# A change to a kernel

A Trainium2 kernel in raw Bass. Each change is traced through the code before it is run; then its result is given, and at the end why.

## The inputs

From the reference program:

~~~python
D_MODEL = 1024
BATCH = 1
SEQ = 512
DEPTH = 2
CHUNK = 64
EPS = 1e-6
GLA_HEADS = 4
GLA_DK = 64
GLA_DV = 128
GLA_GATE_RANK = 16
GLA_GATE_TAU = 16.0
GLA_QK = GLA_HEADS * GLA_DK
GLA_V = GLA_HEADS * GLA_DV
GDN_HEADS = 4
GDN_DK = 128
GDN_DV = 128
GDN_CONV = 4
GDN_QK = GDN_HEADS * GDN_DK
GDN_V = GDN_HEADS * GDN_DV
GDN_QKV = 2 * GDN_QK + GDN_V
AB_SPLITS = [GLA_QK, GLA_QK, GLA_V, GLA_GATE_RANK, GLA_V, GDN_QKV, GDN_HEADS, GDN_HEADS, GDN_V]
AB_IN = sum(AB_SPLITS)
AB_MIX = GLA_V + GDN_V
SWA_Q_HEADS = 16
SWA_KV_HEADS = 4
SWA_GROUP = SWA_Q_HEADS // SWA_KV_HEADS
SWA_HEAD_DIM = 64
WINDOW = 128
WIN_CHUNKS = WINDOW // CHUNK
ROPE_THETA = 10000.0
SWA_SPLITS = [SWA_Q_HEADS * SWA_HEAD_DIM, SWA_KV_HEADS * SWA_HEAD_DIM, SWA_KV_HEADS * SWA_HEAD_DIM]
SWA_IN = sum(SWA_SPLITS)
SWA_OUT = SWA_Q_HEADS * SWA_HEAD_DIM
N_EXPERTS = 16
N_GROUPS = 4
EXPERTS_PER_GROUP = N_EXPERTS // N_GROUPS
TOPK_GROUPS = 1
TOP_K = 2
D_EXPERT = 512
N_EVEN = (DEPTH + 1) // 2
~~~

The reference program's inputs, by name, type and shape:

~~~text
x: float32 [1, 512, 1024]
c: float32 [1, 1024]
positions: int32 [1, 512]
router_w: float32 [1024, 16]
router_bias: float32 [16]
ada_w: float32 [2, 1024, 6144]
ada_b: float32 [2, 6144]
norm_mix: float32 [2, 1024]
norm_ffn: float32 [2, 1024]
ab_w_in: float32 [1, 1024, 3608]
gla_gate_w2: float32 [1, 16, 256]
gla_gate_b: float32 [1, 256]
gla_norm: float32 [1, 128]
gdn_conv: float32 [1, 4, 1536]
gdn_a_log: float32 [1, 4]
gdn_dt_bias: float32 [1, 4]
gdn_norm: float32 [1, 128]
ab_w_out: float32 [1, 1024, 1024]
swa_w_in: float32 [1, 1024, 1536]
swa_q_norm: float32 [1, 64]
swa_k_norm: float32 [1, 64]
swa_sinks: float32 [1, 16]
swa_w_out: float32 [1, 1024, 1024]
moe_w_gate: float32 [2, 16, 1024, 512]
moe_w_up: float32 [2, 16, 1024, 512]
moe_w_down: float32 [2, 16, 512, 1024]
~~~

## The kernel

This version passes the check below. Parts that the changes do not touch are left out, as marked.

~~~python
import itertools
from contextlib import ExitStack
import concourse.bass as bass
import numpy as np
from concourse import mybir
P = 128
SEQ, D = 512, 1024
TT = SEQ // P
KD = D // P
CHUNK = 64
EPS = 1e-6
HEADS = 4
# ... lines 13 to 17 left out
SLOTS = 128
# ... lines 19 to 21 left out
MAXOVER = (2 * SEQ - 1) // SLOTS
# ... lines 23 to 78 left out
class Steps:
    def __init__(self, sem, names, credit=0):
        self.sem, self.names, self.n, self.credit, self.k = sem, list(names), len(names), credit, 0
    def at(self, t, name):
        return (t + self.credit) * self.n + self.names.index(name) + 1
    def one(self, name):
        assert self.names[self.k % self.n] == name, (self.names[self.k % self.n], name)
        self.k += 1
        return 1
def build_block(nc, a, out):
    ctx = ExitStack()
    with ctx:
        def sem(name):
            return ctx.enter_context(nc.semaphore(name))
# ... lines 93 to 152 left out
        a_log = carve("par", HEADS)
        dt_bias = carve("par", HEADS)
        ident_r = carve("par", P, rounded=True)
        gain_col, shift_col, scale_col = (carve("par", KD) for _ in range(3))
        ss = carve("par", TT)
        var = carve("par", TT)
        rstd = carve("par", TT)
        nt1 = carve("par", TT)
        table_out = carve("par", TT)
        const_in = sem("const_in")
        early_in = sem("early_in")
        cond_in = sem("cond_in")
        params_in = sem("params_in")
        x_in = sem("x_in")
        x_again = sem("x_again")
        small_in = sem("small_in")
        gains_in = [sem(f"gains_in{l}") for l in range(2)]
        bias_in = sem("bias_in")
        chunk_in = [sem(f"chunk_in{s}") for s in range(RING)]
        chunk_used = sem("chunk_used")
        phase_done = sem("phase_done")
        out_written = sem("out_written")
        cond_dve = Steps(sem("cond_dve"), ["e1", "rec", "silu"])
        FIRST_DVE = Steps(sem("first_mod_dve"), ["rep"] + [f"k{k}{i}" for i in range(4) for k in range(4)])
        FIRST_PE = Steps(sem("first_mod_pe"), [f"m{i}" for i in range(4)])
        FIRST_EV = Steps(sem("first_mod_ev"), [f"m{i}" for i in range(4)])
        SIDE_DVE = Steps(sem("side_dve"), [f"k{k}" for k in range(KD)])
        MOD_PE = [Steps(sem(f"mod_pe{n}"), [f"r{r}" for r in range(8)]) for n in range(0, 3, 2)]
# ... lines 181 to 187 stand in the diff
        RN_DVE_EV = Steps(sem("row_norm_ev_dve"), ["ev"])
        side_in = [sem(f"side_in{b}") for b in range(3)]
        side_bias = sem("side_bias")
        side_out = sem("side_out")
        pad_ready = sem("pad_ready")
        sums_in = [sem(f"sums_in{n}") for n in range(3)]
        Q_ACT = Steps(sem("quarter_act"), ["high"])
        Q_DVE = Steps(sem("quarter_dve"), ["low"])
        Q_PE = Steps(sem("quarter_pe"), ["used"])
        cond_act = Steps(sem("cond_act"), ["exp"])
        amod_dve = Steps(sem("amod_dve"), ["a1", "a20", "a21"])
        norm_pool = Steps(sem("norm_pool"), ["h1", "h3"])
        norm_act = Steps(sem("norm_act"), ["ss0", "ss1", "ss2", "ss3", "root", "ev0", "ev1", "ev2", "ev3"])
        norm_dve = Steps(sem("norm_dve"), ["var", "n1", "n2", "n3", "rstd"] + [f"hx{t}" for t in range(TT)] + ["h0", "h2", "ev0", "ev1", "ev2", "ev3"])
        TN_ACT = Steps(sem("tile_norm_act"), ["ss", "root"])
        TN_ACT_EV = Steps(sem("tile_norm_ev_act"), ["ev"])
        TN_DVE = Steps(sem("tile_norm_dve"), ["var", "n1", "n2", "n3", "rstd", "hx", "h"])
        TN_DVE_EV = Steps(sem("tile_norm_ev_dve"), ["ev"])
        TN_PE = Steps(sem("tile_norm_pe"), ["lo", "hi"])
        norm_pe = Steps(sem("norm_pe"), [f"{n}{t}" for t in range(TT) for n in ("lo", "hi")])
        proj_pe = Steps(sem("proj_pe"), ["job"])
        proj_act = Steps(sem("proj_act"), ["ev"])
        proj_dve = Steps(sem("proj_dve"), ["ev"])
        conv_dve = Steps(sem("conv_dve"), ["t0", "t1", "t2", "t3"])
        conv_act = Steps(sem("conv_act"), ["silu", "sq"])
        conv_pe = Steps(sem("conv_pe"), ["ss"])
        init_dve = sem("init_dve")
        GATE_PE = Steps(sem("gla_gate_pe"), ["gaT", "z", "cums"])
# ... lines 216 to 223 left out
        GLN_DVE = Steps(sem("gla_norm_dve"), ["var", "n1", "n2", "n3", "rstd", "on0", "on1", "on2", "on3"])
# ... lines 225 to 238 left out
        GDN_DVE = Steps(sem("gdn_dve"), ["vn0", "s0", "vn1", "s1", "zg", "var", "n1", "n2", "n3", "rstd", "on"])
        GDN_ACT = Steps(sem("gdn_act"), ["ss", "rs"])
# ... lines 241 to 247 left out
        QK_ACT = Steps(sem("qk_act"), ["sq", "root"])
        QT_ACT = Steps(sem("qt_act"), ["q", "k"])
        QK_DVE = Steps(sem("qk_dve"), ["ss", "var", "n1", "n2", "n3", "rstd", "a", "b", "c", "rope"])
# ... lines 251 to 297 left out
        CMB_DVE = Steps(sem("combine_dve"), [f"{n}{t}" for t in range(TT) for n in ("y", "x")])
# ... lines 299 to 359 left out
        at, lev_at, xx, pm = (spare[:, 2048 * n:2048 * n + 2048].rearrange("p (t a b) -> p t a b", t=TT, a=HEADS) for n in range(4))
# ... lines 361 to 543 left out
        def _(sp):
# ... lines 545 to 608 left out
            def experts(l):
# ... lines 610 to 625 left out
                n_over = sp.value_load(ovl_i[0:1, 8:9], min_val=0, max_val=MAXOVER)
                with sp.If(n_over > 0):
                    with sp.Fori(0, MAXOVER) as j:
                        with sp.If(n_over > j):
# ... lines 630 to 666 left out
        def _(pool):
# ... lines 668 to 683 left out
            def experts(l):
# ... lines 685 to 694 left out
                    else:
                        pool.wait_ge(ME_ACT[l].sem, ME_ACT[l].at(0, f"y{e}"))
                        scaled(e % 2).then_inc(G.sem, G.one(f"m{e}"))
                        pool.wait_ge(G.sem, G.at(0, f"m{e}"))
                    scatter(l, e % 2, dest_i[:, e:e + 1], y_out[e % 2])
                def over_gather(j):
                    pool.wait_ge(OV_DVE[l].sem, OV_DVE[l].at(j, "idx"))
                    if j == 0:
                        pool.wait_ge(S.sem, S.at(0, f"t{NE - 2}"))
                    else:
                        pool.wait_ge(OV_PE[l].sem, OV_PE[l].at(j - 1, "t"))
                    gather(l, 0, row_over[:], over_xg[l])
                def over_put(j):
                    pool.wait_ge(OV_DVE[l].sem, OV_DVE[l].at(j, "y"))
                    scatter(l, 0, dest_over[:], over_y[l])
                    pool.wait_ge(over_y[l], 16 * j + 16)
                    pool.sem_inc(O.sem, O.one("out"))
                for e in range(2, NE):
                    pool.wait_ge(S.sem, S.at(0, f"t{e - 2}"))
                    gather(l, e % 2, row_i[:, e:e + 1], xg_in[e % 2])
                    if e >= 4:
                        put(e - 4)
                pool.wait_ge(RT_DVE.sem, RT_DVE.at(l, "ovl"))
                n_over = pool.value_load(ovl_i[0:1, 8:9], min_val=0, max_val=MAXOVER)
                O = OV_POOL[l]
                with pool.If(n_over > 0):
                    over_gather(0)
                for e in range(NE - 4, NE):
# ... lines 723 to 732 stand in the diff
            def norm_shift():
                pool.wait_ge(FIRST_EV.sem, FIRST_EV.at(0, "m3"))
                for t in (1, 3):
                    pool.wait_ge(norm_dve.sem, norm_dve.at(0, f"hx{t}"))
                    nc.gpsimd.tensor_tensor(h[:, t], h[:, t], mod[:, 0:D], ALU.add).then_inc(norm_pool.sem, norm_pool.one(f"h{t}"))
            nc.gpsimd.dma_start(mod[0:1, 0:2048], a["ada_b"][0:1, 0:2048]).then_inc(bias_in, 16)
            pool.wait_ge(chunk_in[0], 16)
            nc.gpsimd.dma_start(gain1, bc(a["norm_mix"][0])).then_inc(gains_in[0], 16)
            param(w2aug[0:RANK, :], a["gla_gate_w2"][0])
            param(w2aug[RANK:RANK + 1, :], a["gla_gate_b"][0:1])
            param(conv_w.rearrange("p c k -> p (c k)"), a["conv_cols"])
            param(gla_gain, bc(a["gla_norm"][0]))
            param(gdn_gain, bc(a["gdn_norm"][0]))
            param(q_gain, bc(a["swa_q_norm"][0]))
            param(k_gain, bc(a["swa_k_norm"][0]))
            param(sink, bc(a["swa_sinks"][0]))
            param(router_w, a["router_w"].rearrange("(p k) e -> p k e", p=P))
            param(router_b, bc(a["router_bias"]))
            param(a_log, bc(a["gdn_a_log"][0]))
            param(dt_bias, bc(a["gdn_dt_bias"][0]))
            param(pos_i[:], a["pos_cols"])
            param(gain_col, a["gain_cols"])
            nc.gpsimd.memset(side_pad, 0.0).then_inc(pad_ready, 1)
            norm_shift()
            pool.wait_ge(phase_done, 3 * 2)
            nc.gpsimd.dma_start(gain2, bc(a["norm_ffn"][0])).then_inc(gains_in[0], 16)
            experts(0)
            pool.wait_ge(moe_done, 1)
# ... lines 761 to 766 left out
        def _(pe):
            mm = nc.tensor.matmul
            def turn(dst, src, k=P):
                return nc.tensor.transpose(dst, src, ident[0:k, 0:k])
            def used(ins):
                ins.then_inc(chunk_used, 1)
            def parts_mm(out, a, w, start, stop):
                mm(out, a[1], w[0], start=start, stop=False)
                mm(out, a[0], w[0], start=False, stop=False)
                return mm(out, a[0], w[1], start=False, stop=stop)
            def first_mod():
                pe.wait_ge(FIRST_DVE.sem, FIRST_DVE.at(0, "rep"))
                for i, n in enumerate(FIRST):
                    pe.wait_ge(chunk_in[i], 16)
                    for k in range(4):
                        mm(bank(i), cond_rep[:, k], slot(i)[:, 4 + k], start=(k == 0), stop=False)
                    if i == 0:
                        pe.wait_ge(bias_in, 16)
                        pe.wait_ge(const_in, 16)
                    mm(bank(i), cst("ones")[0:1, :], mod[0:1, 512 * n:512 * n + 512], start=False, stop=False)
                    pe.wait_ge(FIRST_DVE.sem, FIRST_DVE.at(0, f"k3{i}"))
                    mm(bank(i), cst("ones"), part[i], start=False, stop=True).then_inc(FIRST_PE.sem, FIRST_PE.one(f"m{i}"))
            def mod_sums(l, lo, hi):
                S, banks = MOD_PE[l], MOD_BANKS[l]
                for r in range(lo, hi):
                    if r >= len(banks):
                        pe.wait_ge(MOD_ACT[l].sem, MOD_ACT[l].at(0, f"r{r - len(banks)}"))
                    mm(bank(banks[r % len(banks)]), cst("ones"), mod[:, 2048 + 512 * r:2048 + 512 * r + 512], start=True, stop=True
                       ).then_inc(S.sem, S.one(f"r{r}"))
            def mod_columns():
                pe.wait_ge(sums_in[1], 16)
                for k in range(2 * KD):
# ... lines 799 to 805 stand in the diff
                for k in range(KD):
                    ins = turn(bank(4 + 2 * (t % 2) + k // 4)[:, cols(k % 4)], h[:, t, cols(k)])
                ins.then_inc(RN_PE.sem, RN_PE.one("turned"))
            def norm():
                for t in range(TT):
                    if t % 2:
                        pe.wait_ge(norm_pool.sem, norm_pool.at(0, f"h{t}"))
                    else:
                        pe.wait_ge(norm_dve.sem, norm_dve.at(0, f"h{t}"))
                    if t >= 2:
                        pe.wait_ge(norm_act.sem, norm_act.at(0, f"ev{t - 2}"))
                        pe.wait_ge(norm_dve.sem, norm_dve.at(0, f"ev{t - 2}"))
                    for half, name in enumerate(("lo", "hi")):
                        for k in range(4):
                            kk = 4 * half + k
                            ins = turn(bank(4 + 2 * (t % 2) + half)[:, cols(k)], h[:, t, kk * P:kk * P + P])
                        ins.then_inc(norm_pe.sem, norm_pe.one(f"{name}{t}"))
            def project_ab():
                pe.wait_ge(norm_act.sem, norm_act.at(0, "ev3"))
                pe.wait_ge(norm_dve.sem, norm_dve.at(0, "ev3"))
                def sums(ct):
                    pe.wait_ge(conv_act.sem, conv_act.at(ct, "sq"))
                    for t in range(TT):
                        ins = mm(bank(5, TT, 8)[:, t, ct:ct + 1], conv_sq[:, ct % 2, cols(t)], cst("ones", 0, 1),
                                 start=True, stop=True)
                    ins.then_inc(conv_pe.sem, conv_pe.one("ss"))
                for n in range(8):
                    kind = AB_KIND[n]
                    for q in range(4):
# ... lines 835 to 1206 left out
            def experts(l):
# ... lines 1208 to 1244 left out
                def over_turn(j):
                    pe.wait_ge(over_xg[l], 16 * j + 16)
                    turn_rows(0).then_inc(O.sem, O.one("t"))
                def over_block(j):
                    pe.wait_ge(OV.sem, OV.at(j, "xl"))
                    if type(j) is int:
                        pe.wait_ge(SA.sem, SA.at(0, f"sg{NE - 1}"))
                    for w in range(2):
                        for half in range(2):
                            name = "gu"[w] + "ab"[half]
                            pe.wait_ge(OV.sem, OV.at(j, "l" + name))
                            gate_up(w, half, over_high(w, half), over_half(l, w, half, True)).then_inc(O.sem, O.one(name))
                    pe.wait_ge(OV.sem, OV.at(j, "he"))
                    turn_hidden().then_inc(O.sem, O.one("ht"))
                    pe.wait_ge(OV.sem, OV.at(j, "hl"))
                    if type(j) is int:
                        pe.wait_ge(SV.sem, SV.at(0, f"y{NE - 1}"))
                    else:
                        pe.wait_ge(OV.sem, OV.at(j - 1, "y"))
                    for half in range(2):
                        name = "d" + "ab"[half]
                        pe.wait_ge(OV.sem, OV.at(j, "l" + name))
                        down(half, over_high(2, half), over_half(l, 2, half, True)).then_inc(O.sem, O.one(name))
                turn_he(NE - 1)
                pe.wait_ge(RT_DVE.sem, RT_DVE.at(l, "ovl"))
                n_over = pe.value_load(ovl_i[0:1, 8:9], min_val=0, max_val=MAXOVER)
                with pe.If(n_over > 0):
                    over_turn(0)
# ... lines 1273 to 1282 stand in the diff
            project_ab()
            nc.tensor.drain().then_inc(phase_done, 1)
            pe.wait_ge(phase_done, 3 * 1)
            gla()
            nc.tensor.drain().then_inc(phase_done, 1)
            pe.wait_ge(phase_done, 3 * 2)
            gdn_pre()
            gdn_inverses()
            gdn_prep(0)
            gdn_solve(0)
            for t in range(TT):
                gdn(t)
            pe.wait_ge(sums_in[0], 16)
            mod_sums(0, 0, 4)
            turn_output_b(TT - 1)
            mod_sums(0, 4, 8)
            nc.tensor.drain().then_inc(phase_done, 1)
            pe.wait_ge(phase_done, 3 * 3)
            project_out(0)
            nc.tensor.drain().then_inc(phase_done, 1)
            router(0)
            experts(0)
            nc.tensor.drain().then_inc(experts_through, 1)
            nc.tensor.drain().then_inc(phase_done, 1)
            pe.wait_ge(phase_done, 3 * 5)
            mod_columns()
            project_swa()
            nc.tensor.drain().then_inc(phase_done, 1)
            pe.wait_ge(phase_done, 3 * 6)
# ... lines 1312 to 1315 left out
            nc.tensor.drain().then_inc(phase_done, 1)
            router(1)
            experts(1)
            nc.tensor.drain().then_inc(phase_done, 1)
        @block.scalar
        def _(act):
            def f(out, in_, fn=ACT.Copy, **kw):
                return nc.scalar.activation(out, in_, fn, **kw)
            tables = itertools.count()
            def table(fn):
                n = next(tables)
                r = slice(32 * (n // TT), 32 * (n // TT) + 1)
                f(table_out[r, n % TT:n % TT + 1], cst("ones", 0, 1)[r], fn)
            def high_part(qi):
                c, _, _ = split_chunks[qi // 4]
                if qi % 4 == 0:
                    act.wait_ge(chunk_in[c % RING], loaded(c))
                    if c == first[("ab", 0)] + 1:
                        act.wait_ge(small_in, 16)
                if qi >= 3:
                    act.wait_ge(*quarter_used(qi - 3))
                w, high, _ = quarter(qi)
                f(high, w).then_inc(Q_ACT.sem, Q_ACT.one("high"))
            def first_norm():
                act.wait_ge(x_in, 16)
                act.wait_ge(cond_dve.sem, cond_dve.at(0, "silu"))
                for t in range(TT):
                    if t:
                        act.wait_ge(norm_act.sem, norm_act.at(0, f"ss{t - 1}"))
# ... lines 1345 to 1358 stand in the diff
                for k in range(4):
                    ins = f(hT[:, k, cols(t)], bank(4 + 2 * (t % 2))[:, cols(k)], ACT.Identity, bias=shift_col[:, k:k + 1], scale=scale_col[:, k:k + 1])
                ins.then_inc(RN_ACT_EV.sem, RN_ACT_EV.one("ev"))
            def put_mod(l, lo, hi):
                S, banks = MOD_ACT[l], MOD_BANKS[l]
                for r in range(lo, hi):
                    act.wait_ge(MOD_PE[l].sem, MOD_PE[l].at(0, f"r{r}"))
                    f(mod[:, 2048 + 512 * r:2048 + 512 * r + 512], bank(banks[r % len(banks)])).then_inc(S.sem, S.one(f"r{r}"))
            def rope_turns():
                act.wait_ge(ROPE_DVE.sem, ROPE_DVE.at(0, "c"))
                f(sn, rr, ACT.Sin).then_inc(ROPE_ACT.sem, ROPE_ACT.one("sin"))
                f(cs, rc, ACT.Sin).then_inc(ROPE_ACT.sem, ROPE_ACT.one("cos"))
                act.wait_ge(ROPE_ACT.sem, ROPE_ACT.at(0, "cos"))
            def norm():
                for t in range(TT):
                    act.wait_ge(norm_pe.sem, norm_pe.at(0, f"lo{t}"))
                    act.wait_ge(norm_pe.sem, norm_pe.at(0, f"hi{t}"))
                    b = 4 + 2 * (t % 2)
                    f(hT_high[:, :, cols(t)], ps[:, b:b + 2].rearrange("p b (k n) -> p (b k) n", k=4)).then_inc(norm_act.sem, norm_act.one(f"ev{t}"))
            def expert_high(l, m, half):
                S, SA, q = ME_PE[l], ME_ACT[l], 2 * m + half
                if half == 0:
                    act.wait_ge(moe_in[m % MSLOTS], 16 * (m // MSLOTS + 1) + 16 * (3 * NE // MSLOTS) * l)
                if q >= MHIGHS:
                    act.wait_ge(S.sem, S.at(0, half_name((q - MHIGHS) // 2, (q - MHIGHS) % 2)))
                if q == MHIGHS - 1:
                    act.wait_ge(TN_DVE.sem, TN_DVE.at(TT * l + TT - 1, "h"))
                f(highs[q % MHIGHS], half_of(l, m, half)).then_inc(SA.sem, SA.one("h" + half_name(m, half)))
            def norm_tiles(l):
# ... lines 1388 to 1391 left out
                for t in range(TT):
# ... lines 1393 to 1400 left out
                    f(rstd[:, t:t + 1], var[:, t:t + 1], ACT.Abs_reciprocal_sqrt).then_inc(TN_ACT.sem, TN_ACT.one("root"))
# ... lines 1402 to 1406 left out
            def project_ab():
# ... lines 1408 to 1410 left out
                def conv(ct):
# ... lines 1412 to 1416 left out
                    f(conv_sq[:, ct % 2], qkvT[:, ct, 3:3 + SEQ], ACT.Square).then_inc(conv_act.sem, conv_act.one("sq"))
# ... lines 1418 to 1443 left out
            def gla():
# ... lines 1445 to 1448 left out
                f(gate_e, gate_a, ACT.Exp, scale=-1.0).then_inc(GATE_ACT.sem, GATE_ACT.one("e"))
# ... lines 1450 to 1452 left out
                f(eb_all, ps[:, 4:8, 0:256], ACT.Exp, scale=1.0 / 16).then_inc(GATE_ACT.sem, GATE_ACT.one("eb"))
                f(enb_all, ps[:, 4:8, 0:256], ACT.Exp, scale=-1.0 / 16).then_inc(GATE_ACT.sem, GATE_ACT.one("enb"))
                f(ekb_all, ps[:, 4:8, 256:512], ACT.Exp, scale=1.0 / 16).then_inc(GATE_ACT.sem, GATE_ACT.one("ekb"))
# ... lines 1456 to 1467 left out
            def gdn_pre():
                act.wait_ge(PRE_DVE.sem, PRE_DVE.at(0, "au"))
                f(pre_l, pre_a, ACT.Exp, scale=-1.0).then_inc(PRE_ACT.sem, PRE_ACT.one("e"))
# ... lines 1471 to 1502 left out
            def gdn(t):
# ... lines 1504 to 1515 left out
                f(sm_b[:, 2], sm_b[:, 1], ACT.Abs_reciprocal_sqrt).then_inc(GDN_ACT.sem, GDN_ACT.one("rs"))
                if t + 1 < TT:
                    table(ACT.Exp)
            def project_swa():
                for jj, (n, t) in enumerate(swa_jobs):
                    j = NJ + jj
                    if t == 0:
                        put_normed(n + 1)
# ... lines 1524 to 1531 left out
            def qk_stats(t):
# ... lines 1533 to 1537 left out
                f(sq2[:, QW:1280], pkv[:, t, 0:256], ACT.Square).then_inc(QK_ACT.sem, QK_ACT.one("sq"))
# ... lines 1539 to 1578 left out
            def experts(l):
# ... lines 1580 to 1602 left out
                f(r_e, bank(LOGIT_BANK, TT, NE), ACT.Exp, scale=-1.0).then_inc(RT_ACT.sem, RT_ACT.one("exp"))
# ... lines 1604 to 1621 left out
                act.wait_ge(RT_DVE.sem, RT_DVE.at(l, "ovl"))
                n_over = act.value_load(ovl_i[0:1, 8:9], min_val=0, max_val=MAXOVER)
                O, OP = OV_ACT[l], OV_PE[l]
                def split_high(w, half):
                    f(over_high(w, half), over_half(l, w, half)).then_inc(O.sem, O.one("h" + PART[w] + "ab"[half]))
                def over_first(j):
                    act.wait_ge(OP.sem, OP.at(j, "t"))
                    f(xT[:, 0], ps[:, X_BANK:X_BANK + 2].rearrange("p b (k n) -> p (b k) n", k=4)).then_inc(O.sem, O.one("xh"))
                    act.wait_ge(over_in[l][0], 16 * j + 16)
                    if type(j) is int:
                        act.wait_ge(S.sem, S.at(0, f"d{NE - 2}b"))
                    else:
                        act.wait_ge(OP.sem, OP.at(j - 1, "db"))
                    split_high(0, 0)
                    split_high(0, 1)
                    act.wait_ge(over_in[l][1], 16 * j + 16)
                    split_high(1, 0)
                def over_rest(j):
                    if type(j) is int:
                        act.wait_ge(S.sem, S.at(0, f"d{NE - 1}b"))
                        act.wait_ge(SV.sem, SV.at(0, f"he{NE - 1}"))
                    split_high(1, 1)
                    act.wait_ge(over_in[l][2], 16 * j + 16)
                    split_high(2, 0)
                    act.wait_ge(OP.sem, OP.at(j, "gb"))
                    f(sg, bank(GATE_BANK), ACT.Silu).then_inc(O.sem, O.one("sg"))
                    split_high(2, 1)
                    act.wait_ge(OP.sem, OP.at(j, "ht"))
                    f(heT[:, 0], bank(TURN_BANK, 4, P)).then_inc(O.sem, O.one("hh"))
# ... lines 1651 to 1660 stand in the diff
            f(junk_wide[:, 0:KD], cond, ACT.Exp, scale=-1.0).then_inc(cond_act.sem, cond_act.one("exp"))
            nc.scalar.dma_start(early_mod[:, 0:NEARLY], a["consts"][:, 0:NEARLY]).then_inc(early_in, 16)
            first_norm()
            norm()
            project_ab()
            nc.scalar.drain().then_inc(phase_done, 1)
            act.wait_ge(phase_done, 3 * 1)
            gla()
            nc.scalar.drain().then_inc(phase_done, 1)
            act.wait_ge(phase_done, 3 * 2)
            gdn_pre()
            gdn_inverses()
            gdn_prep(0)
            gdn_solve(0)
            for t in range(TT):
                gdn(t)
            put_mod(0, 0, 4)
            put_output_b(TT - 1)
            put_mod(0, 4, 8)
            act.drain().then_inc(phase_done, 1)
            act.wait_ge(phase_done, 3 * 3)
            norm_tiles(0)
            nc.scalar.drain().then_inc(phase_done, 1)
            experts(0)
            nc.scalar.drain().then_inc(phase_done, 1)
# ... lines 1686 to 1696 stand in the diff
            swa()
            nc.scalar.drain().then_inc(phase_done, 1)
            act.wait_ge(phase_done, 3 * 7)
            norm_tiles(1)
            nc.scalar.drain().then_inc(phase_done, 1)
            experts(1)
            nc.scalar.drain().then_inc(phase_done, 1)
        @block.vector
        def _(dve):
            v = nc.vector
            def newton(st, r, y, vr, t1, last="rstd"):
                v.tensor_tensor(t1, y, y, ALU.mult).then_inc(st.sem, st.one("n1"))
                dve.wait_ge(st.sem, st.at(r, "n1"))
                v.tensor_tensor(t1, t1, vr, ALU.mult).then_inc(st.sem, st.one("n2"))
                dve.wait_ge(st.sem, st.at(r, "n2"))
                v.tensor_scalar(t1, t1, -0.5, 1.5, ALU.mult, ALU.add).then_inc(st.sem, st.one("n3"))
                dve.wait_ge(st.sem, st.at(r, "n3"))
                v.tensor_tensor(y, y, t1, ALU.mult).then_inc(st.sem, st.one(last))
                dve.wait_ge(st.sem, st.at(r, last))
            def put_first(i):
                n = FIRST[i]
                dve.wait_ge(FIRST_PE.sem, FIRST_PE.at(0, f"m{i}"))
                v.tensor_copy(mod[:, 512 * n:512 * n + 512], bank(i)).then_inc(FIRST_EV.sem, FIRST_EV.one(f"m{i}"))
            def side(u):
                S, i, k = SIDE_DVE, u // KD, u % KD
                dve.wait_ge(side_in[u % 3], 16 * (u // 3 + 1))
                if k == 0:
                    dve.wait_ge(side_bias, 16 * i + 16)
# ... lines 1725 to 1774 left out
            def refine_rstd():
                dve.wait_ge(norm_act.sem, norm_act.at(0, "root"))
                newton(norm_dve, 0, rstd[:], var[:], nt1[:])
            def scaled_rows(t):
                return v.scalar_tensor_tensor(out=h[:, t], in0=x[:, t], scalar=rstd[:, t:t + 1], in1=mod[:, D:2 * D],
# ... lines 1780 to 1792 left out
            def mod_columns():
                dve.wait_ge(COL_PE.sem, COL_PE.at(0, "cols"))
                v.tensor_copy(shift_col, bank(3)[:, 0:KD]).then_inc(COL_DVE.sem, COL_DVE.one("shift"))
                v.scalar_tensor_tensor(out=scale_col, in0=bank(3)[:, KD:2 * KD], scalar=1.0, in1=gain_col,
                                       op0=ALU.add, op1=ALU.mult).then_inc(COL_DVE.sem, COL_DVE.one("scale"))
                dve.wait_ge(COL_DVE.sem, COL_DVE.at(0, "scale"))
            def row_root(t):
                c = slice(t, t + 1)
                dve.wait_ge(RN_ACT.sem, RN_ACT.at(t, "sq"))
                v.tensor_scalar(var[:, c], ss[:, c], 1.0 / D, EPS, ALU.mult, ALU.add).then_inc(RN_DVE.sem, RN_DVE.one("var"))
                dve.wait_ge(RN_DVE.sem, RN_DVE.at(t, "var"))
                dve.wait_ge(RN_ACT.sem, RN_ACT.at(t, "rs"))
                newton(RN_DVE, t, rstd[:, c], var[:, c], nt1[:, c])
            def put_normed(t):
                dve.wait_ge(RN_PE.sem, RN_PE.at(t, "turned"))
                for k in range(4, KD):
                    ins = v.tensor_scalar(hT[:, k, cols(t)], bank(5 + 2 * (t % 2))[:, cols(k - 4)], scale_col[:, k:k + 1], shift_col[:, k:k + 1],
                                          ALU.mult, ALU.add)
                ins.then_inc(RN_DVE_EV.sem, RN_DVE_EV.one("ev"))
# ... lines 1812 to 2025 left out
            def gdn(t):
# ... lines 2027 to 2054 left out
                head_norm(S, GDN_ACT, t, sm_b, bank(0), zg_b, on_b, "rs")
            def norm_tile(l, t):
                u = TT * l + t
                shift, scale = mod[:, 3 * D:4 * D], mod[:, 4 * D:5 * D]
# ... lines 2059 to 2063 left out
                newton(TN_DVE, u, rstd[:, c], var[:, c], nt1[:, c])
                v.scalar_tensor_tensor(out=hx_tmp, in0=x[:, t], scalar=rstd[:, c], in1=scale,
# ... lines 2066 to 2077 left out
            def combine(l, t):
                C = CMB_DVE
                dve.wait_ge(yt_in[t], 16 * (l + 1))
                v.tensor_tensor(x[:, t], x[:, t], yt[t][:, 0:D], ALU.add).then_inc(C.sem, C.one(f"y{t}"))
                dve.wait_ge(C.sem, C.at(l, f"y{t}"))
                v.tensor_tensor(x[:, t], x[:, t], yt[t][:, D:2 * D], ALU.add).then_inc(C.sem, C.one(f"x{t}"))
# ... lines 2084 to 2108 left out
            def project_swa():
                v.memset(kTz, 0.0).then_inc(init_dve, 1)
                dve.wait_ge(init_dve, 5)
                for jj, (n, t) in enumerate(swa_jobs):
                    j = NJ + jj
                    if t == 0:
                        put_normed(n + 1)
# ... lines 2116 to 2151 left out
            def qk_heads(t, early, late):
# ... lines 2153 to 2155 left out
                dve.wait_ge(QK_ACT.sem, QK_ACT.at(t, "sq"))
# ... lines 2157 to 2290 left out
                pick(0, bank(2)[:, 0:64]).then_inc(R.sem, R.one("at"))
                dve.wait_ge(R.sem, R.at(l, "at"))
# ... lines 2293 to 2340 left out
            def experts(l):
# ... lines 2342 to 2362 left out
                def over_index(j):
                    at_ = slice(16, 17) if type(j) is int else bass.ds(j + 16, 1)
                    e = dve.value_load(ovl_i[0:1, at_], min_val=0, max_val=3 * NE - 1)
                    if type(j) is not int:
                        dve.wait_ge(OV_POOL[l].sem, OV_POOL[l].at(j - 1, "out"))
                    v.tensor_copy(row_over[:], row_i[:, bass.ds(e + NE, 1)])
                    v.tensor_copy(dest_over[:], dest_i[:, bass.ds(e + NE, 1)])
                    v.tensor_copy(wov, wsl[:, bass.ds(e + NE, 1)]).then_inc(O.sem, O.one("idx"))
# ... lines 2371 to 2377 left out
                def over_first(j):
                    dve.wait_ge(OA.sem, OA.at(j, "xh"))
                    v.tensor_tensor(xT[:, 1], ps[:, X_BANK:X_BANK + 2].rearrange("p b (k n) -> p (b k) n", k=4), xT[:, 0].bitcast(F32),
                                    ALU.subtract).then_inc(O.sem, O.one("xl"))
                    split_low(j, 0, 0)
                    split_low(j, 0, 1)
                    split_low(j, 1, 0)
                def over_rest(j):
                    split_low(j, 1, 1)
                    split_low(j, 2, 0)
                    dve.wait_ge(OP.sem, OP.at(j, "ub"))
                    dve.wait_ge(OA.sem, OA.at(j, "sg"))
                    hidden_(wov[:, 0:1]).then_inc(O.sem, O.one("he"))
                    split_low(j, 2, 1)
                    dve.wait_ge(OA.sem, OA.at(j, "hh"))
                    v.tensor_tensor(heT[:, 1], bank(TURN_BANK, 4, P), heT[:, 0].bitcast(F32), ALU.subtract).then_inc(O.sem, O.one("hl"))
                    dve.wait_ge(OP.sem, OP.at(j, "db"))
                    if type(j) is int:
                        dve.wait_ge(y_out[0], 16 * (NE // 2) * (l + 1))
                    gated(0).then_inc(O.sem, O.one("y"))
                n_over = dve.value_load(ovl_i[0:1, 8:9], min_val=0, max_val=MAXOVER)
                with dve.If(n_over > 0):
                    over_index(0)
                x_low(0)
                for e in range(NE):
                    if e:
                        low_parts(e, 1)
                        hidden_low(e - 1)
                        low_parts(e - 1, 2)
                    if e + 1 < NE:
                        low_parts(e + 1, 0, (0, ))
                    hidden(e)
                    if e + 1 < NE:
                        x_low(e + 1)
                        low_parts(e + 1, 0, (1, ))
                low_parts(NE - 1, 2)
                hidden_low(NE - 1)
                with dve.If(n_over > 0):
                    over_first(0)
                dve.wait_ge(S.sem, S.at(0, f"d{NE - 1}b"))
                dve.wait_ge(y_out[(NE - 1) % 2], 16 * ((NE - 1) // 2) + 16 * (NE // 2) * l)
# ... lines 2419 to 2429 stand in the diff
            v.tensor_copy(ident_r, ident)
            dve.wait_ge(params_in, 16 * NPARAMS)
            dve.wait_ge(early_in, 16)
            project_ab()
            v.drain().then_inc(phase_done, 1)
            dve.wait_ge(phase_done, 3 * 1)
            v.memset(gaT[0:32, :], 1.0)
            for z_ in (kz, ku, at_g):
                v.memset(z_, 0.0)
            v.memset(st_g, 0.0).then_inc(init_dve, 1)
            dve.wait_ge(init_dve, 2)
            gla()
            v.drain().then_inc(phase_done, 1)
            dve.wait_ge(phase_done, 3 * 2)
            v.memset(vn, 0.0)
            v.memset(st_b, 0.0).then_inc(init_dve, 1)
            dve.wait_ge(init_dve, 3)
            gdn_pre()
            gdn_inverses()
            v.memset(ku_b, 0.0).then_inc(init_dve, 1)
            gdn_rep(0)
            gdn_prep_decays(0)
            dve.wait_ge(init_dve, 4)
            gdn_prep_products(0)
            gdn_prep_solve(0)
            gdn_u(0)
            gdn_rep(1)
            for t in range(TT):
                gdn(t)
            v.drain().then_inc(phase_done, 1)
            dve.wait_ge(phase_done, 3 * 3)
            project_out(0)
            v.drain().then_inc(phase_done, 1)
            experts(0)
# ... lines 2464 to 2478 stand in the diff
            dve.wait_ge(phase_done, 3 * 6)
            swa()
            v.drain().then_inc(phase_done, 1)
            dve.wait_ge(phase_done, 3 * 7)
            project_out(1)
            v.drain().then_inc(phase_done, 1)
            experts(1)
            for t in range(TT):
                combine(1, t)
            v.drain().then_inc(phase_done, 1)
def laid_out(inputs):
    r = {k: np.ascontiguousarray(v) for k, v in inputs.items()}
    r["c_cols"] = np.ascontiguousarray(r.pop("c").reshape(KD, P).T)
    r["conv_cols"] = np.ascontiguousarray(r.pop("gdn_conv").reshape(4, 12, P).transpose(2, 1, 0).reshape(P, 48))
    r["pos_cols"] = np.ascontiguousarray(r.pop("positions").reshape(TT, P).T)
    r["gain_cols"] = np.ascontiguousarray(r["norm_mix"][1].reshape(KD, P).T)
    r["consts"] = constants()
    return r
def kernel(**inputs):
    import concourse.bacc as bacc
    from concourse.bass_utils import run_bass_kernel_spmd
    nc = bacc.Bacc("TRN2", target_bir_lowering=False, num_devices=1)
    arrays, a = {}, {}
    for name, v in laid_out(inputs).items():
        arrays[f"in_{name}_dram"] = v
        a[name] = nc.dram_tensor(f"in_{name}_dram", v.shape, mybir.dt.from_np(v.dtype), kind="ExternalInput").ap()
    out = nc.dram_tensor("out_0_dram", (1, SEQ, D), F32, kind="ExternalOutput").ap()
    build_block(nc, a, out)
    return run_bass_kernel_spmd(nc, [arrays], core_ids=[0]).results[0]["out_0_dram"]
~~~

## The check

Each version is built for the chip and then run in the instruction-level simulator with its race detector on. The run must end, and the outputs must be finite and agree with the reference within bounds. A version can fail by a data race, a semaphore race, a deadlock, NaN or inf, wrong values, a read of memory that it has not written, or a refusal by the build. The simulator fills memory that was never written with NaN and refuses most reads of bytes that still belong to an earlier tile. The race detector takes semaphore waits and drains, with what follows from them, as order. Queue order serves between TensorE's matmuls and transposes, except in the row-tile case below; on another engine it does not order a compute instruction's write after an earlier compute instruction's read, whatever the distance. It also counts as data races, when nothing orders them, two engines on one PSUM bank and 32-partition quadrant, reads included; two matmuls from different row tiles of one tiling mode into one bank and quadrant; and two Pool instructions in which different Q7 cores both read or both write the same 16 partitions, the cores being counted from each operand's start partition. A wait on an engine's compute instruction covers its earlier compute instructions. Most reads of SBUF or PSUM bytes last written under another tensor's name are refused, padding included.

## Change 1, to the kernel above

~~~diff
--- before.py
+++ after.py
@@ -181,7 +181,8 @@
         MOD_ACT = [Steps(sem(f"mod_act{n}"), [f"r{r}" for r in range(8)]) for n in range(0, 3, 2)]
         COL_PE = Steps(sem("mod_columns_pe"), ["cols"])
         COL_DVE = Steps(sem("mod_columns_dve"), ["shift", "scale"])
-        RN_ACT = Steps(sem("row_norm_act"), ["sq", "rs", "xn"])
+        RN_ACT = Steps(sem("row_norm_act"), ["sq", "rs"])
+        RN_ACT_X = Steps(sem("row_norm_rows"), ["xn"])
         RN_DVE = Steps(sem("row_norm_dve"), ["var", "n1", "n2", "n3", "rstd"])
         RN_PE = Steps(sem("row_norm_pe"), ["turned"])
         RN_ACT_EV = Steps(sem("row_norm_ev_act"), ["ev"])
@@ -723,10 +724,11 @@
                     put(e)
                 with pool.If(n_over > 0):
                     over_put(0)
-                    for j in range(1, MAXOVER):
-                        with pool.If(n_over > j):
-                            over_gather(j)
-                            over_put(j)
+                    with pool.If(n_over > 1):
+                        for j in range(1, MAXOVER):
+                            with pool.If(n_over > j):
+                                over_gather(j)
+                                over_put(j)
                 for s in range(2):
                     pool.wait_ge(y_out[s], 16 * (NE // 2) * (l + 1))
                 pool.sem_inc(moe_done, 1)
@@ -799,7 +801,7 @@
                     ins = mm(bank(3)[:, k:k + 1], sums[:, cols(k)], cst("ones", 0, 1), start=True, stop=True)
                 ins.then_inc(COL_PE.sem, COL_PE.one("cols"))
             def turn_rows_normed(t):
-                pe.wait_ge(RN_ACT.sem, RN_ACT.at(t, "xn"))
+                pe.wait_ge(RN_ACT_X.sem, RN_ACT_X.at(t, "xn"))
                 if t >= 2:
                     pe.wait_ge(RN_ACT_EV.sem, RN_ACT_EV.at(t - 2, "ev"))
                     pe.wait_ge(RN_DVE_EV.sem, RN_DVE_EV.at(t - 2, "ev"))
@@ -1273,10 +1275,11 @@
                 down_(NE - 1)
                 with pe.If(n_over > 0):
                     over_block(0)
-                    with pe.Fori(1, MAXOVER) as j:
-                        with pe.If(n_over > j):
-                            over_turn(j)
-                            over_block(j)
+                    with pe.If(n_over > 1):
+                        with pe.Fori(1, MAXOVER) as j:
+                            with pe.If(n_over > j):
+                                over_turn(j)
+                                over_block(j)
             first_mod()
             pe.wait_ge(const_in, 16)
             norm()
@@ -1345,14 +1348,15 @@
                     f(junk_wide, x[:, t], ACT.Square, accum_out=ss[:, t:t + 1]).then_inc(norm_act.sem, norm_act.one(f"ss{t}"))
                 act.wait_ge(norm_dve.sem, norm_dve.at(0, "var"))
                 f(rstd[:], var[:], ACT.Abs_reciprocal_sqrt).then_inc(norm_act.sem, norm_act.one("root"))
-            def row_norm(t):
+            def row_root(t):
                 c = slice(t, t + 1)
                 act.wait_ge(CMB_DVE.sem, CMB_DVE.at(0, f"x{t}"))
                 f(junk_wide, x[:, t], ACT.Square, accum_out=ss[:, c]).then_inc(RN_ACT.sem, RN_ACT.one("sq"))
                 act.wait_ge(RN_DVE.sem, RN_DVE.at(t, "var"))
                 f(rstd[:, c], var[:, c], ACT.Abs_reciprocal_sqrt).then_inc(RN_ACT.sem, RN_ACT.one("rs"))
+            def row_norm(t):
                 act.wait_ge(RN_DVE.sem, RN_DVE.at(t, "rstd"))
-                f(h[:, t], x[:, t], ACT.Copy, scale=rstd[:, c]).then_inc(RN_ACT.sem, RN_ACT.one("xn"))
+                f(h[:, t], x[:, t], ACT.Copy, scale=rstd[:, t:t + 1]).then_inc(RN_ACT.sem, RN_ACT_X.one("xn"))
             def put_normed(t):
                 act.wait_ge(RN_PE.sem, RN_PE.at(t, "turned"))
                 act.wait_ge(COL_DVE.sem, COL_DVE.at(0, "scale"))
@@ -1651,10 +1655,11 @@
                 with act.If(n_over > 0):
                     over_first(0)
                     over_rest(0)
-                    with act.Fori(1, MAXOVER) as j:
-                        with act.If(n_over > j):
-                            over_first(j)
-                            over_rest(j)
+                    with act.If(n_over > 1):
+                        with act.Fori(1, MAXOVER) as j:
+                            with act.If(n_over > j):
+                                over_first(j)
+                                over_rest(j)
             nc.scalar.dma_start(const[:], a["consts"][:, NEARLY:NCONST]).then_inc(const_in, 16)
             nc.scalar.dma_start(x[:], a["x"][0].rearrange("(t p) d -> p t d", p=P)).then_inc(x_in, 16)
             act.wait_ge(cond_in, 16)
@@ -1686,11 +1691,14 @@
             act.wait_ge(phase_done, 3 * 5)
             rope_turns()
             table(ACT.Abs_reciprocal_sqrt)
+            row_root(0)
             row_norm(0)
+            row_root(1)
+            put_normed(0)
             row_norm(1)
-            put_normed(0)
-            row_norm(2)
-            row_norm(3)
+            for t in range(2, TT):
+                row_root(t)
+                row_norm(t)
             project_swa()
             nc.scalar.drain().then_inc(phase_done, 1)
             act.wait_ge(phase_done, 3 * 6)
@@ -2419,11 +2427,12 @@
                 gated((NE - 1) % 2).then_inc(SV.sem, SV.one(f"y{NE - 1}"))
                 with dve.If(n_over > 0):
                     over_rest(0)
-                    with dve.Fori(1, MAXOVER) as j:
-                        with dve.If(n_over > j):
-                            over_index(j)
-                            over_first(j)
-                            over_rest(j)
+                    with dve.If(n_over > 1):
+                        with dve.Fori(1, MAXOVER) as j:
+                            with dve.If(n_over > j):
+                                over_index(j)
+                                over_first(j)
+                                over_rest(j)
             first_norm()
             norm()
             dve.wait_ge(const_in, 16)
@@ -2464,15 +2473,15 @@
             v.drain().then_inc(phase_done, 1)
             dve.wait_ge(phase_done, 3 * 5)
             rope_angles()
+            mod_columns()
             combine(0, 0)
             combine(0, 1)
-            mod_columns()
             row_root(0)
-            combine(0, 2)
             row_root(1)
             put_normed(0)
+            combine(0, 2)
+            row_root(2)
             combine(0, 3)
-            row_root(2)
             row_root(3)
             project_swa()
             v.drain().then_inc(phase_done, 1)
~~~

### Trace

1. The hunks, in order.
   - Steps: `RN_ACT` shrinks from `["sq", "rs", "xn"]` to `["sq", "rs"]`. A new `RN_ACT_X` on semaphore `row_norm_rows` holds `["xn"]`.
   - Pool, PE, ACT and DVE `experts`: the overflow loop over j = 1..6 is wrapped in `If(n_over > 1)`. No buffer changes.
   - PE `turn_rows_normed`: the wait moves from `RN_ACT` to `RN_ACT_X.at(t, "xn")`.
   - ACT `row_norm` is split into `row_root` (writes `ss`, `rstd`, `junk_wide`) and `row_norm` (writes `h[:, t]`).
   - ACT call order: `put_normed(0)` now stands between `row_root(1)` and `row_norm(1)`.
   - DVE call order: `mod_columns()` goes first, `row_root(1)` and `put_normed(0)` go before `combine(0, 2)`, and `row_root(2)` goes before `combine(0, 3)`.

2. Step arithmetic of the split counters. `at(t, name)` is `(t + credit) * n + index + 1`, and credit is 0 for both. `RN_ACT` now has n = 2, so sq0 = 1, rs0 = 2, sq1 = 3, rs1 = 4, sq2 = 5, rs2 = 6, sq3 = 7, rs3 = 8. `RN_ACT_X` has n = 1, so xn0 = 1, xn1 = 2, xn2 = 3, xn3 = 4. The build-time assertion in `one` asks only for names in cyclic order. `RN_ACT` gets sq, rs, sq, rs and so on, and `RN_ACT_X` gets xn four times, so no assertion stops the build.

3. Do the increments go to the semaphores that these numbers describe? The two lines of `row_root` use `RN_ACT.sem` with `RN_ACT.one`. The line of `row_norm` reads `.then_inc(RN_ACT.sem, RN_ACT_X.one("xn"))`. The name count advances in `RN_ACT_X`, but the hardware increment goes to `RN_ACT.sem`. `one` returns the plain integer 1, so nothing ties the two together. The real sequence on `RN_ACT.sem` from ACT's program is therefore sq0 → 1, rs0 → 2, xn0 → 3, sq1 → 4, rs1 → 5. Among the printed lines nothing increments `RN_ACT_X.sem`.

4. First consequence, on DVE. `row_root(0)` waits `RN_ACT` ≥ 1 (sq0), writes `var[:, 0:1]`, then waits ≥ 2 (rs0) and runs `newton`, which ends with RN_DVE `rstd` at 5. These are right. Next comes `row_root(1)`: `dve.wait_ge(RN_ACT.sem, RN_ACT.at(t, "sq"))` waits for 3. The value 3 is reached by xn0, not by sq1. Then `v.tensor_scalar(var[:, c], ss[:, c], ...)` reads `ss[:, 1:2]`.

5. Is that read ordered with its writer by something else? The writer is ACT's `f(junk_wide, x[:, 1], ACT.Square, accum_out=ss[:, c])`, issued after xn0. It waits on `CMB_DVE.at(0, "x1")`, which DVE raises in `combine(0, 1)` before `row_root(0)`, so that wait is already met and does not hold the Square until after the DVE read. In the other direction DVE waits only for the third increment, which covers xn0 and ACT's earlier instructions. The Square is later than xn0 and is not covered. The waits inside `newton` concern DVE's own steps. So DVE's read of `ss[:, 1:2]` and ACT's write of the same four bytes per partition have no order between them, on any schedule. They also fall close in time: both become eligible on xn0's completion, and the Square runs over 1024 elements.

6. The next wait in the same trip is also short. DVE waits `RN_ACT.at(1, "rs")` = 4, which sq1 meets. The first `newton` multiply then reads `rstd[:, 1:2]` while ACT's `Abs_reciprocal_sqrt` into it would raise 5. This is a second unordered pair, reached after the first.

7. Could the counter at 3 be a semaphore race instead? All increments of `RN_ACT.sem` come from ACT. The Trainium skill, on PSUM, states that ScalarE's queue is strict FIFO, and here ACT additionally waits on `RN_DVE` var and rstd between rs0 and xn0. The third increment is a definite one, xn0. The wait is met by one definite increment, though not the intended one. The fault lies in the data it fails to protect.

8. Second consequence, on PE. `pe.wait_ge(RN_ACT_X.sem, RN_ACT_X.at(t, "xn"))` for t = 0 asks for 1 on a semaphore that no printed line raises. PE stops there, so `RN_PE` "turned" never fires. ACT stops in `put_normed(0)` at `RN_PE.at(0, "turned")`, and DVE stops in its own `put_normed(0)` at the same wait. This is a certain hang. It becomes visible only once every engine has stalled, and DVE passes `row_root(1)` before it reaches `put_normed(0)`.

9. Does DVE reach `row_root(1)` without needing the stalled PE wait? It needs `mod_columns` first, which waits `COL_PE` "cols". PE issues those matmuls in `mod_columns()` before `project_swa()`, after `sums_in[1]`. `turn_rows_normed` has no printed call before that, and its calls lie in left-out lines; in the printed order PE calls `mod_columns()` and then `project_swa()`. `combine(0, 0)` and `combine(0, 1)` need `yt_in`, which does not depend on PE's row turns. ACT's `row_root(0)` and `row_norm(0)` need only `CMB_DVE` and `RN_DVE`. So xn0 completes, value 3 arrives, and the unordered read happens before the stall.

10. Does moving `mod_columns()` before the combines break anything? It waits `COL_PE`, reads bank 3 and `gain_col`, and writes `shift_col` and `scale_col`. `gain_col` was loaded with the params, covered by `params_in`. ACT's `put_normed` waits `COL_DVE` "scale", and an ACT wait on that covers "shift" before it. No fault here.

11. Does the combine order break anything? `combine(0, 2)` now follows `put_normed(0)`. The `CMB_DVE` names still come in the order y0, x0, y1, x1, y2, x2, y3, x3. `RN_DVE` still runs rows 0, 1, 2, 3. Order is kept.

12. The nested `If(n_over > 1)`. `MAXOVER` = 1023 // 128 = 7, so j runs 1 to 6. For n_over = 0 or 1 no inner body ran before either, since `n_over > j` fails for all j ≥ 1. For n_over ≥ 2 the same bodies run. All four engines load the same `ovl_i[0:1, 8:9]` value, so they agree. The build-time step calls are made once per engine as before. This closes.

13. Ranking. The wrong semaphore in `row_norm` gives an unordered read of `ss[:, 1:2]` in DVE's `row_root(1)`, certain and met while the engines still move. The hang on `RN_ACT_X` is equally certain but shows later, when DVE and ACT have come to `put_normed(0)`. The printed lines give nothing that would stop the build earlier. The forecast is a data race between ACT's Square accumulator write and DVE's `var` read, with the hang as the alternative if the detector reports only after the run ends.

Verdict before the run: it fails with a data race (chance of passing: 2 in 100).

### Result

The version failed with a data race.

~~~text
RaceCondition: Single-core race (core 0)
READ(par_59) without proper synchronization with prior op WRITE(par_59) which is Activation instruction #392, but this READ is only synchronized with Activation instructions through #391.
Prior Instruction I-8562 : ACT Activation wait:S[combine_dve]>=4 out=[dt.float32@work_61_set+17516:[[18540, 128], [1, 1024]], dt.float32@par_59_set+1017:[[1112, 128], [1, 1]]] in=[dt.float32@x_51_set+1024:[[4096, 128], [1, 1024]], 0, 1, 0] func=ActivationFunctionType.Square  update:S[row_norm_act]++1
Current Instruction I-11143 : DVE TensorScalarPtr wait:S[row_norm_act]>=3 out=[dt.float32@par_59_set+1021:[[1112, 128], [1, 1]]] in=[dt.float32@par_59_set+1017:[[1112, 128], [1, 1]], 0.0009765625, 0.000001] op0=AluOpType.mult reverse0=False op1=AluOpType.add reverse1=False apply_transpose=False is_tensor_scalar_addr=False is_scalar_tensor_tensor=False is_tensor_tensor_scan=False negate_second_output=False  update:S[row_norm_dve]++1
~~~

## Trying a fix

Trace steps 3 to 5 found this: I-11143's `row_norm_act` >= 3 is met by xn0, Activation instruction #391, not by I-8562's Square, #392, which writes `par_59` at 1017. Raising `RN_ACT_X.sem` in `row_norm` restores the count and also supplies step 8's missing increment.

~~~diff
--- before.py
+++ after.py
@@ -1357,5 +1357,5 @@
             def row_norm(t):
                 act.wait_ge(RN_DVE.sem, RN_DVE.at(t, "rstd"))
-                f(h[:, t], x[:, t], ACT.Copy, scale=rstd[:, t:t + 1]).then_inc(RN_ACT.sem, RN_ACT_X.one("xn"))
+                f(h[:, t], x[:, t], ACT.Copy, scale=rstd[:, t:t + 1]).then_inc(RN_ACT_X.sem, RN_ACT_X.one("xn"))
             def put_normed(t):
                 act.wait_ge(RN_PE.sem, RN_PE.at(t, "turned"))
~~~

With xn off `RN_ACT.sem`, sq1 raises it to 3 and rs1 to 4, so both reads in `row_root(1)` are covered. `RN_ACT_X.sem` reaches 1 to 4, which releases PE for each row. No semaphore or buffer is added. The remaining risk is a fault that the early stop hid, in the new order of `mod_columns`, `put_normed(0)` and the combines, or in the nested If blocks; the printed waits give none. Chance of passing: 90 in 100.

The patched version passed the check.

The patched version passed, which confirms the semaphore as the fault; it was not run on a chip. The one-line patch cures it and gives up no overlap and no part of the change. That PE is released "for each row" rests on calls of `turn_rows_normed` in left-out lines. The new call order and the nested `If` blocks passed together with the rest; no run tested them alone.

## Why change 1 failed

The deciding rule is the check's: waits and drains, with what follows from them, order two engines, and a wait on one engine's count covers the compute instruction whose increment meets it and that engine's earlier compute instructions, not its later ones. Before the change `RN_ACT` had three names, so the second row's Square was waited for at 4, and it was itself the fourth increment on that semaphore.

A chip would be harmed too. The Trainium skill's architecture page says engines run in parallel and synchronize only through semaphores, so DVE can read `ss` before the Square has finished (not run).

The trace in hindsight. Step 3 decided it by comparing `.then_inc(RN_ACT.sem, RN_ACT_X.one("xn"))` with the two-name arithmetic; step 5 then named the exact pair.

Two steps are false in a detail. Step 7 says that ACT waits on `RN_DVE` var and rstd between rs0 and xn0; in `row_root` the wait on var comes before the `Abs_reciprocal_sqrt`, thus between sq0 and rs0, and only the wait on rstd stands between rs0 and xn0. That the third increment is xn0 still holds, since all three come from ACT in order. Step 12 says "The build-time step calls are made once per engine": Pool's `for j in range(1, MAXOVER)` traces its body six times. Its finding is unaffected.

Step 8's hang was not seen in a run, since the race ended the failing one first. It rests on PE's calls of `turn_rows_normed` in left-out lines, and on the absence of any other increment there; the patched version, whose line raises `RN_ACT_X.sem`, ran to its end. Step 10's cover by `params_in` also rests on a left-out helper.

To carry over. When a step counter is split in two, check for each `then_inc` that the semaphore and the `one` call belong to the same counter, since the name assertion checks only the latter. Then recount the waits on both semaphores for more than the first row: here the first row's waits on the old one are still right, and the second row's show the fault.
